# A change to a kernel

A Trainium2 kernel in raw Bass. Each change is traced through the code before it is run; then its result is given, and at the end why.

## The inputs

From the reference program:

~~~python
D_MODEL = 1024
BATCH = 1
SEQ = 256
DEPTH = 1
CHUNK = 64
D_POOL = D_MODEL // 2
POOL_WINDOWS = (2, 4, 8, 16)
POOL_GROUPS = len(POOL_WINDOWS)
POOL_GROUP_DIM = D_POOL // POOL_GROUPS
D_CONV = D_MODEL // 2
CONV_WIDTH = 3
D_IN = D_POOL + 3 * D_CONV + 2 * D_MODEL
N_KEYS = 128
N_EXPERTS = N_KEYS * N_KEYS
PEER_HEADS = 8
PEER_QUERY_DIM = 256
PEER_HALF = PEER_QUERY_DIM // 2
PEER_TOPK = 16
PEER_TOKEN_BLOCK = 128
RMS_EPS = 1e-6
A_HEADS = 8
A_HEAD_DIM = 128
IDX_HEADS = 8
IDX_DIM = 64
TOPK_MAX = 256
Q_BLOCK = 128
REL_BUCKETS = 32
REL_MAX_DIST = 128
B_HEADS = 8
B_HEAD_DIM = D_MODEL // B_HEADS
B_CHUNK = 64
C_HEADS = 4
C_QK_DIM = 256
C_V_DIM = 512
C_CHUNK = 128
N_GROUPS = 4
EXPERTS_PER_GROUP = 8
N_EXPERTS_2 = N_GROUPS * EXPERTS_PER_GROUP
EXPERT_TOPK = 2
D_EXPERT = 512
EPS = 1e-6
A_WIDTH = A_HEADS * A_HEAD_DIM
B_WIDTH = B_HEADS * B_HEAD_DIM
C_QK_WIDTH = C_HEADS * C_QK_DIM
C_V_WIDTH = C_HEADS * C_V_DIM
N_IN = sum(IN_SPLITS)
_drawn_inputs = setup_inputs
def setup_inputs(seed=0):
    out = dict(first_inputs(seed))
    for name, value in second_inputs(seed + 1).items():
        if name != "x":
            out[name + "_2"] = value
    return out
def setup_inputs(seed=0):
    import zlib
    import numpy as np
    out = dict(_drawn_inputs(seed))
    spreads = {}
    factors = {'pool_scale': 2.871,
     'rel_bias_2': 2.79,
     'norm2_g_2': 3.129,
     'hgrn_norm_g_2': 8.0,
     'router_group_b_2': 8.0,
     'router_expert_b_2': 8.0}
    for name, (base, spread) in spreads.items():
        noise = np.random.default_rng([zlib.crc32(name.encode()), seed]).standard_normal(out[name].shape)
        drawn = base * np.exp(spread * noise) if base else spread * noise
        out[name] = jnp.asarray(drawn.astype(out[name].dtype))
    for name, factor in factors.items():
        out[name] = (out[name] * factor).astype(out[name].dtype)
    return out
~~~

## The kernel

This version passes the check below. Parts that the changes do not touch are left out, as marked.

~~~python
from contextlib import ExitStack
import numpy as np
import concourse.bass as bass
from concourse import mybir
F32 = mybir.dt.float32
F32R = mybir.dt.float32r
U32 = mybir.dt.uint32
I32 = mybir.dt.int32
ALU = mybir.AluOpType
ACT = mybir.ActivationFunctionType
AX = mybir.AxisListType
P = 128
RING = 3
PARTS = 4
NGB = 9
CAP = 128
BIG = 3.0e38
# ... lines 18 to 20 left out
C_COS, C_SIN, C_DEC, C_INV, C_OH = 144, 400, 656, 1680, 2704
C_MOE = 2704 + 640
C_END = C_MOE + 384
class Queue:
# ... lines 25 to 27 left out
    def wait(self, *tokens):
        for t in tokens:
            if not t:
                continue
            if isinstance(t, list):
                self.wait(*t)
                continue
            sem, value = t
            if self.met.get(sem.name, 0) < value:
                self.met[sem.name] = value
                self.ops.append(lambda e, s=sem, v=value: e.wait_ge(s, v))
    def last(self):
        return (self.sem, self.count) if self.count else None
    def do(self, fn, *tokens):
        if self.linked:
            self.wait(self.last())
        self.wait(*tokens)
        self.count += 1
        self.ops.append(lambda e: fn(e).then_inc(self.sem, 1))
        return (self.sem, self.count)
    def plain(self, fn, *tokens):
        self.wait(*tokens)
        self.ops.append(fn)
    def dma(self, group, fn, *tokens):
        self.wait(*tokens)
        group.count += 16
        self.ops.append(lambda e: fn(e).then_inc(group.sem, 16))
        return (group.sem, group.count)
# ... lines 56 to 58 left out
class Chunk:
    def __init__(self, n, src, cols, sems):
        self.n, self.src, self.cols, self.slot = n, src, cols, n % RING
        self.tok = (sems[n % RING], 16 * (n // RING + 1))
        self.done = None
class Bank:
    def __init__(self, ap):
        self.ap, self.free = ap, None
class Part:
    def __init__(self, chunk, view, last, eng):
        self.chunk, self.view, self.last, self.eng = chunk, view, last, eng
class Splitter:
    def __init__(self, T, A, chunk, bufs):
        self.T, self.A, self.chunk, self.bufs = T, A, chunk, bufs
        self.free = [None] * len(bufs)
        self.parts, self.taken, self.made = [], 0, 0
    def expect(self, src, engines, cut):
        c = self.chunk(src)
        c.done = []
        for q in range(4):
            if cut == "cols":
                v = c.ap.rearrange("p (k n) -> p k n", k=8)[:, :, q * 128:q * 128 + 128]
# ... lines 81 to 92 stand in the diff
        hi, lo = self.bufs[i]
        if p.view.ndim == 3:
            hi, lo = (t.rearrange("p (k n) -> p k n", k=8) for t in (hi, lo))
        p.hi, p.lo = hi, lo
        a = self.A.do(lambda e: e.activation(hi, p.view, ACT.Copy), p.chunk.tok, self.free[i])
        p.tok = p.eng.do(lambda e: e.tensor_tensor(lo, p.view, hi.bitcast(F32), ALU.subtract), a, p.chunk.tok,
                         self.free[i])
        p.chunk.done = [a, p.tok] + p.chunk.done[:3]
    def give(self, p, token):
        self.free[self.parts.index(p) % PARTS] = token
def free_dims(ap, *dims):
    return bass.AP(tensor=ap.tensor, offset=ap.offset, ap=[list(ap.ap[0])] + [list(d) for d in dims])
def build(nc, a, out):
    ctx = ExitStack()
    with ctx:
# ... lines 108 to 113 left out
        grow = [sb(f"g{i}", 1024) for i in range(4)]
        cid = sb("cid", 144)
# ... lines 116 to 118 left out
        rr_d = nc.dram_tensor("rr_scratch", [8, 512], F32, kind="Internal").ap()
        ring_sems = [sem(f"s_ring{i}") for i in range(RING)]
        V = Queue(sem("s_dve"), True)
        A = Queue(sem("s_act"), True)
        G = Queue(sem("s_pool"), True)
        T = Queue(sem("s_pe"), False)
        def group(name):
            return Group(sem("d_" + name))
        chunks = []
        def chunk(src, cols=4096):
            c = Chunk(len(chunks), src, cols, ring_sems)
            chunks.append(c)
            c.ap = ring[c.slot][:, 0:cols]
            return c
        usable = list(range(8))
        turn = [0]
        def bank():
            b = banks[usable[turn[0] % len(usable)]]
            turn[0] += 1
            return b
        scopes = [ExitStack()]
        names = [0]
        def ar(n, dt=F32):
            names[0] += 1
            return scopes[-1].enter_context(nc.sbuf_tensor(f"t{names[0]}", [P, n], dt))[:, :]
        def inner():
            scopes.append(ExitStack())
        def leave():
            scopes.pop().close()
        def barrier():
            toks = [q.last() for q in (T, A, V, G)]
            for q in (T, A, V, G):
                q.wait(*toks)
            return toks
        def split_bufs():
            return [(ar(1024, F32R), ar(1024, F32R)) for _ in range(PARTS)]
        def r3(ap, n):
            return ap.rearrange("p (a b) -> p a b", a=n)
        def mm(o, l, r, start, stop):
            return lambda e: e.matmul(o, l, r, start=start, stop=stop)
# ... lines 159 to 167 stand in the diff
        pgw = ar(512)
        invc = ar(1024)
        pcs = ar(4)
        cvw = ar(12)
        A.dma(g_c, lambda e: e.dma_start(pgw, a["pgw"]))
# ... lines 173 to 181 stand in the diff
        row_load(A, g_c, 2, a["g_final"])
        A.dma(g_c, lambda e: e.dma_start(cs, a["c_2"]))
        c_tok = A.dma(g_c, lambda e: e.dma_start(adab[0:12, :], a["ada_b_2"].rearrange("o (n c) -> (o n) c", n=12)))
        def rmsnorm(src, g, dst, junk, cols, *toks, tiles=(0, 1)):
            first, end = tiles[0], tiles[-1] + 1
            ss, (ms, sq, r, t) = st[:, 0:2], (st[:, 2 * i + first:2 * i + end] for i in range(1, 5))
            for tt in tiles:
                s = A.do(lambda e, tt=tt: e.activation(junk, src[:, tt, :], ACT.Square,
                                                       accum_out=ss[:, tt:tt + 1]), *toks)
            m = V.do(lambda e: e.tensor_scalar(ms, ss[:, first:end], 1.0 / cols, 1e-6, ALU.mult, ALU.add), s)
            s = A.do(lambda e: e.activation(sq, ms, ACT.Sqrt), m)
            inv_sqrt(r, sq, ms, t, s)
            for tt in tiles:
                k = V.do(lambda e, tt=tt: e.scalar_tensor_tensor(
                    out=dst[:, tt, :], in0=src[:, tt, :], scalar=st[:, 6 + tt:7 + tt], in1=g,
                    op0=ALU.mult, op1=ALU.mult), *toks)
            return k
# ... lines 199 to 204 left out
        def copy_out(n, dst, src, *toks):
            if n % 2:
                return A.do(lambda e: e.activation(dst, src, ACT.Copy), *toks)
            return V.do(lambda e: e.tensor_copy(dst, src), *toks)
# ... lines 209 to 243 left out
        def proj_t(sp, rhs, evac, *toks):
            xh, xl = rhs
            for half in range(2):
                b = bank()
                for j in range(2):
                    p = sp.take()
                    o = b.ap[:, j * 256:j * 256 + 256]
                    for k in range(8):
                        T.plain(mm(o, p.lo[:, k, :], xh[:, k, :], k == 0, False), p.tok, b.free, *toks)
                    for k in range(8):
                        T.plain(mm(o, p.hi[:, k, :], xl[:, k, :], False, False))
                    for k in range(8):
                        f = mm(o, p.hi[:, k, :], xh[:, k, :], False, k == 7)
                        if k == 7:
                            t = T.do(f)
                        else:
                            T.plain(f)
                    sp.give(p, t)
                    if j == 1:
                        b.free = evac(half, b.ap, t)
                    yield
        def proj_n(sp, lhs, evac, *toks):
            xh, xl = lhs
            bs = [bank(), bank()]
            for q in range(4):
                p = sp.take()
                ts = []
                for tt in range(2):
                    rows = slice(tt * 128, tt * 128 + 128)
# ... lines 273 to 281 left out
                sp.give(p, ts[1])
                if q == 3:
                    for tt in range(2):
                        bs[tt].free = evac(tt, bs[tt].ap, ts[tt])
                yield
# ... lines 287 to 304 stand in the diff
        pf_f = ar(1024)
        pp = [r3(ar(n * 272), n) for n in (4, 4, 3, 2, 1)]
        cu = r3(ar(4 * 258), 4)
        zb, zv, aT, bT = (r3(ar(1024), 4) for _ in range(4))
        pf, cy = r3(pf_f, 4), zv
        mT = r3(ar(2048), 8)
        tmp = r3(ar(512), 2)
        sp = Splitter(T, A, chunk, split_bufs())
# ... lines 313 to 327 left out
        c_wo = []
        for n in range(2):
            c_wo.append(chunk(a["w_out"][n]))
            ada_chunk()
# ... lines 332 to 338 stand in the diff
        t_om = [None, None]
        def modulation():
# ... lines 341 to 374 left out
        for name, dst, off in (("p", pp[0], 16), ("c", cu, 2), ("b", zb, 0), ("v", zv, 0)):
            def evac(half, ps, t, dst=dst, off=off, name=name):
                k = copy_out(1, dst[:, 2 * half:2 * half + 2, off:off + 256], r3(ps, 2), t)
                pre.setdefault(name, []).append(k)
                return k
# ... lines 380 to 390 left out
        for half in range(2):
# ... lines 392 to 418 left out
                    def evac(half, ps, t, n=n):
                        k = A.do(lambda e: e.activation(dst[:, 4 * n + 2 * half:4 * n + 2 * half + 2, :], r3(ps, 2),
                                                        ACT.Sigmoid), t, free)
                        got.append(k)
                        return k
# ... lines 424 to 442 left out
        t_m = None
        for br, (c, rhs, toks) in enumerate(((c_wbp, aT, t_a), (c_wbc, bT, t_b))):
# ... lines 445 to 447 left out
            for q in range(4):
                t, t_m = branch(c.tok, tmp,
                                lambda blk, w=w, rhs=rhs: [(w[:, k, blk * 128:blk * 128 + 128], rhs[:, k, :])
                                                           for k in range(4)],
                                (2 * q, 2 * q + 1), sg[:, 2 * q:2 * q + 2, :], t_sg[q],
                                2 * q, br == 0, toks)
# ... lines 454 to 466 stand in the diff
        barrier()
        leave()
        inner()
        hN = r3(hold, 2)
        idx_u = ar(256).bitcast(U32)
        wts = ar(256)
        act = ar(256)
        S_f = ar(2 * 16 * 128)
        S = S_f.rearrange("p (t h k) -> p t h k", t=2, h=16)
        S2 = ar(256)
        tops = ar(512).rearrange("p (t h k) -> p t h k", t=2, h=16)
        topi = ar(512).bitcast(U32).rearrange("p (t h k) -> p t h k", t=2, h=16)
        topf = ar(512).rearrange("p (t h k) -> p t h k", t=2, h=16)
        cand = ar(2048)
        oh = cand
        junk = cand[:, 0:1024]
        fs = ar(256)
        fp = ar(256).bitcast(U32)
        fa = ar(256).bitcast(U32)
        faf = ar(256)
        ab = [ar(256) for _ in range(2)]
        sm = ar(64)
        qT_f = ar(4096)
# ... lines 490 to 533 stand in the diff
            def top16(src, tmp, vals, idx, *toks):
                v(lambda e: e.max(vals[:, 0:8], src), *toks)
                v(lambda e: e.max_index(idx[:, 0:8], vals[:, 0:8], src))
# ... lines 537 to 585 stand in the diff
        k1 = row_load(A, g_r[1], 1, mod_d[1, :], t_h2, t_md)
        t_sh = row_load(A, g_r[3], 3, mod_d[0, :], t_md)
# ... lines 588 to 592 left out
        def finish(tt):
            rmsnorm(x, grow[2][:, :], x, junk, 1024, V.last(), tiles=(tt,))
# ... lines 595 to 601 stand in the diff
            s = ng[0] % NGB
# ... lines 603 to 609 stand in the diff
                gather(col)
                s, t = got[col]
                V.do(lambda e, s=s, col=col, hN=hN: e.tensor_tensor_reduce(
# ... lines 613 to 636 stand in the diff
        inner()
        hT = (r3(ar(2048, F32R), 8), r3(ar(2048, F32R), 8))
        mT = r3(ar(2048), 8)
        sg = r3(hold, 8)
        rel = ar(512)
        tmp = r3(rel, 2)
        sp = Splitter(T, A, chunk, split_bufs())
        def run_t(dst, n, toks_out, fn=ACT.Copy):
            def evac(half, ps, t):
                d = dst[:, 4 * n + 2 * half:4 * n + 2 * half + 2, :]
                k = A.do(lambda e: e.activation(d, r3(ps, 2), fn), t)
                toks_out.append(k)
                return k
            return proj_t(sp, hT, evac, ht)
        def run_n(dst, n, toks_out):
            def evac(tt, ps, t):
                d = dst[:, tt, n * 512:n * 512 + 512]
                k = A.do(lambda e: e.activation(d, ps, ACT.Copy), t)
                toks_out.append(k)
                return k
            return proj_n(sp, hT, evac, ht)
        def run_silu(dst, toks_out, free, fix=None):
            def evac(tt, ps, t):
                d = dst[tt]
                k = A.do(lambda e: e.activation(d, ps, ACT.Sigmoid), t, free)
                k = V.do(lambda e: e.tensor_tensor(d, d, ps, ALU.mult), k)
                k2 = V.do(lambda e: e.tensor_tensor(r3(d, 4), r3(d, 4), fix, ALU.mult)) if fix is not None else k
                toks_out.append(k2)
                return k
# ... lines 666 to 702 left out
        toks = [T.last(), A.last(), V.last(), G.last()]
# ... lines 704 to 716 left out
        m8 = ar(8)
        mx = ar(48)
# ... lines 719 to 743 stand in the diff
                t_rev = A.dma(g_rev, lambda e, tt=tt, n=n, h=h: e.dma_start(
                    bias[tt][:, h, :], bass.AP(tensor=rr_d.tensor, offset=h * 512 + 128 - tt * 128,
                                               ap=[[1, 128], [1, n]])), t_rr)
# ... lines 747 to 761 left out
        A.do(lambda e, b=b: e.activation(ikE[0:64, :], b.ap[0:64, 0:256], ACT.Copy), t, z1)
        b.free = t_ik = A.do(lambda e, b=b: e.activation(ikO[64:128, :], b.ap[64:128, 0:256], ACT.Copy), t, z2)
        b = bank()
        for tt in range(2):
            o = b.ap[:, tt * 8:tt * 8 + 8]
            for k in range(8):
                xs = slice(tt * 128, tt * 128 + 128)
# ... lines 769 to 775 left out
        b.free = t_iw = V.do(lambda e, b=b: e.tensor_scalar(iw, r3(b.ap[:, 0:16], 2), IDX_SCALE, None, ALU.mult), t)
        for tt in range(2):
# ... lines 778 to 808 left out
        for n in range(2):
            go(run_t(aq, n, t_aq))
        t_bias = []
        for tt in range(2):
            hs = 4 >> tt
# ... lines 814 to 820 stand in the diff
        av = r3(ar(2048), 2)
        for n in range(2):
            go(run_t(ak, n, t_aq))
        for tt in range(2):
# ... lines 825 to 848 left out
        for tt in range(2):
# ... lines 850 to 860 left out
        for tt in range(2):
# ... lines 862 to 888 left out
        t_m = merge(raw["a"], oaT, 8, True, t_oa, t_sg)
        toks = barrier()
        leave()
        inner()
        bq, bk, bb, E, Gt = (ar(2048) for _ in range(5))
# ... lines 894 to 909 left out
        G.do(lambda e, E=E: e.memset(E, 1.0))
# ... lines 911 to 921 left out
        V.do(lambda e, bk=bk: e.tensor_tensor(b3(bk), b3(bk), om_b, ALU.mult), t_bf)
        V.do(lambda e, bk=bk: e.tensor_tensor(b3(bk), b3(bk), lb_b, ALU.add))
        t_f = V.do(lambda e, bl=bl, bk=bk: e.tensor_scalar(bl, bk, 2.0 ** -63, None, ALU.max))
        V.do(lambda e, bk=bk: e.tensor_scalar(bk, bk, -1.0, 1.0, ALU.mult, ALU.add))
# ... lines 926 to 993 left out
        V.do(lambda e, E=E, Gt=Gt, bk=bk: e.tensor_tensor(hv(Gt, 0), hv(E, 0), hv(bk, 0), ALU.mult), k, t_mm)
# ... lines 995 to 1012 left out
        for tt in range(2):
# ... lines 1014 to 1028 left out
        V.do(lambda e, sqj=sqj, bq=bq: e.tensor_tensor(sqj, bq, bq, ALU.mult), t_on)
        h_ss, h_ms, h_sq, h_r, h_t = (sst[:, 16 * i:16 * i + 16] for i in range(5))
        V.do(lambda e, sqj=sqj: e.tensor_reduce(h_ss, r3(sqj, 16), AX.X, ALU.add))
        t_e = V.do(lambda e: e.tensor_scalar(h_ms, h_ss, 1.0 / 128, 1e-6, ALU.mult, ALU.add))
        for _ in filler:
# ... lines 1034 to 1036 left out
        V.do(lambda e, bq=bq: e.tensor_tensor(r3(bq, 16), r3(bq, 16), free_dims(h_r, [1, 16], [0, 128]), ALU.mult))
# ... lines 1038 to 1040 left out
        t_m = merge(raw["b"], obT, 8, False, t_ob, t_sg)
        toks = barrier()
        leave()
        inner()
        cq, ck_ = ar(2048), ar(2048)
# ... lines 1046 to 1061 left out
        for src in (cq, ck_):
# ... lines 1063 to 1133 left out
        t_m = merge(raw["c"], ocT, 16, False, t_oc, t_sg)
        hN = r3(hold, 2)
        for tt in range(2):
# ... lines 1137 to 1153 left out
        toks = barrier()
        leave()
        inner()
        hT = r3(ar(2048), 8)
        junk = ar(1024)
# ... lines 1159 to 1161 left out
        sc4 = ar(96)
        s8 = ar(200)
# ... lines 1164 to 1174 left out
        bufs = split_bufs()
        yg = [ar(1024) for _ in range(2)]
        ytmp = ar(512)
        ctx.callback(leave)
        ctx.callback(leave)
        g_o = group("moe")
        A.dma(g_o, lambda e: e.dma_start(rw, a["rw"]), toks)
# ... lines 1182 to 1187 stand in the diff
            for k in range(8):
                f = mm(b.ap[:, tt * 36:tt * 36 + 36], hT[:, k, tt * 128:tt * 128 + 128], rw3[:, k, :], k == 0, k == 7)
# ... lines 1190 to 1194 left out
        b.free = V.do(lambda e, b=b: e.tensor_tensor(lg3, r3(b.ap[:, 0:72], 2), free_dims(rbb, [0, 2], [1, 36]), ALU.add), t, t_go)
        gl = lg3[:, :, 0:4]
        vv = lambda o, n: free_dims(sc4[:, o:o + 1], [n, 2], [1, n])
        vb = lambda o, n: free_dims(sc4[:, o:o + 1], [1, 2], [0, n])
# ... lines 1199 to 1211 stand in the diff
        T.plain(mm(b.ap[:, 4:8], ones, sc4[:, 16:20], True, False))
        T.plain(mm(b.ap[:, 4:8], tri, sc4[:, 20:24], False, True))
        T.plain(mm(b.ap[:, 8:12], ones, sc4[:, 16:20], True, False))
        t = T.do(mm(b.ap[:, 8:12], ones, sc4[:, 20:24], False, True))
        V.do(lambda e, b=b: e.tensor_scalar(pos[:, 0:8], b.ap[:, 0:8], 1.0, None, ALU.add), t)
        V.do(lambda e: e.tensor_tensor(pos[:, 0:8], pos[:, 0:8], sc4[:, 16:24], ALU.mult))
        V.do(lambda e: e.tensor_scalar(pos[:, 0:8], pos[:, 0:8], -1.0, None, ALU.add))
# ... lines 1219 to 1252 stand in the diff
                        sel[:, tt * 512 + g * 128:tt * 512 + g * 128 + 128], cm[:, 0:128], float(first),
                        pos[:, 4 * tt + g:4 * tt + g + 1], ALU.add, ALU.is_equal), t_go, T.last())
            if CAP < 128:
                t_sel = V.do(lambda e: e.memset(sel.rearrange("p (a b) -> p a b", b=128)[:, :, CAP:128], 0.0))
            t_xg = []
            for k in range(8):
                b = bank()
                T.plain(mm(b.ap[:, :], hN[:, 0, k * 128:k * 128 + 128], sel[:, 0:512], True, False), b.free, t_sel, t_hn)
                t = T.do(mm(b.ap[:, :], hN[:, 1, k * 128:k * 128 + 128], sel[:, 512:1024], False, True))
                q = A.do(lambda e, k=k, b=b: e.activation(xg[0][:, k, :], b.ap, ACT.Copy), t)
# ... lines 1263 to 1276 stand in the diff
                        f = mm(b.ap[:, g * 8:g * 8 + 8], sel[:, tt * 512 + g * 128:tt * 512 + g * 128 + 128],
                               s8[:, 80 + 8 * tt:88 + 8 * tt], tt == 0, tt == 1)
# ... lines 1279 to 1294 left out
            def up(ex, between):
                g = ex // 8
                hb, sb_ = hge[ex % 2], sgb[ex % 2]
                got = []
                rows = slice(g * 128, g * 128 + 128)
# ... lines 1300 to 1333 left out
                b.free = done["hT", ex] = V.do(lambda e, b=b: e.tensor_tensor(
                    hl, r3(b.ap, 4), hh.bitcast(F32), ALU.subtract), k, done.get(("d", ex - 2)))
# ... lines 1336 to 1359 left out
            def back(g):
                for tt in range(2):
                    for n in range(2):
# ... lines 1363 to 1366 left out
                        xs = x[:, tt, n * 512:n * 512 + 512]
# ... lines 1368 to 1371 left out
            for ex in range(32):
                if ex < 31:
                    up(ex + 1, lambda: turned(ex))
                else:
                    turned(ex)
                down(ex)
# ... lines 1378 to 1384 stand in the diff
            T2, V2, A2 = (Queue(sem(f"s_{n}{p}"), n != "pe") for n in ("pe", "dve", "act"))
            for q in (T2, V2, A2):
                q.wait(*marks)
            sems2 = [sem(f"s_ring{i}_{p}") for i in range(RING)]
            more = []
            def chunk2(src, more=more, sems2=sems2):
                c = Chunk(len(more), src, 4096, sems2)
                more.append(c)
                c.ap = ring[c.slot][:, :]
                return c
# ... lines 1395 to 1401 stand in the diff
                q.wait(T2.last(), V2.last(), A2.last())
            rest.append((p, T2, V2, A2, more, marks))
            for q, q2 in ((T, T2), (V, V2), (A, A2)):
                q.ops.append((p, q2.ops))
# ... lines 1406 to 1409 left out
        A.wait(t_out)
# ... lines 1411 to 1420 left out
        def load(e, cs, before):
            for c in cs:
                if c.n >= RING:
                    done = cs[c.n - RING].done
                    for t in (done if isinstance(done, list) else [done]):
                        e.wait_ge(*t)
                elif before:
                    for t in before:
                        e.wait_ge(*t)
# ... lines 1430 to 1436 stand in the diff
                    load(e, more, marks)
        @block.tensor
        def _(e):
            run(e, T.ops)
        @block.vector
        def _(e):
            run(e, V.ops)
        @block.scalar
        def _(e):
            run(e, A.ops)
        @block.gpsimd
        def _(e):
# ... lines 1449 to 1485 left out
    def cols(w, cw=512):
# ... lines 1487 to 1493 left out
    aq, ak, av, iq, ik, iw, bq, bf, bi, bg, cq, ck, cv, cg, ga, gb, gc = (
        w2[:, offs[n]:offs[n + 1]] for n in range(17))
# ... lines 1496 to 1498 left out
    cst, masks = constants()
# ... lines 1500 to 1533 left out
~~~

## The check

Each version is built for the chip and then run in the instruction-level simulator with its race detector on. The run must end, and the outputs must be finite and agree with the reference within bounds. A version can fail by a data race, a semaphore race, a deadlock, NaN or inf, wrong values, a read of memory that it has not written, or a refusal by the build. The simulator fills memory that was never written with NaN and refuses most reads of bytes that still belong to an earlier tile.

## Change 1, to the kernel above

~~~diff
--- before.py
+++ after.py
@@ -81,12 +81,14 @@
             else:
                 v = c.ap[:, q * 1024:q * 1024 + 1024]
             self.parts.append(Part(c, v, q == 3, engines[q % len(engines)]))
+    def ahead(self, n):
+        while self.made < min(n, len(self.parts)):
+            self.split(self.made)
+            self.made += 1
     def take(self):
         n = self.taken
         self.taken += 1
-        while self.made < min(n + PARTS, len(self.parts)):
-            self.split(self.made)
-            self.made += 1
+        self.ahead(n + PARTS)
         return self.parts[n]
     def split(self, n):
         p, i = self.parts[n], n % PARTS
@@ -159,9 +161,12 @@
         x = r3(x_t[:, :], 2)
         ident = cid[:, C_ID:C_ID + 128]
         iota = cid[:, C_IOTA:C_IOTA + 16]
-        g_c = group("const")
-        A.dma(g_c, lambda e: e.dma_start(x, a["x"].rearrange("b (t p) d -> p (b t) d", p=P)))
-        A.dma(g_c, lambda e: e.dma_start(cid[:, :], a["cst"][:, 0:144]))
+        g_c, g_x = group("const"), group("x")
+        A.dma(g_x, lambda e: e.dma_start(x, a["x"].rearrange("b (t p) d -> p (b t) d", p=P)))
+        A.dma(g_x, lambda e: e.dma_start(cid[:, :], a["cst"][:, 0:144]))
+        def row_load(q, grp, i, src, *toks):
+            return q.dma(grp, lambda e: e.dma_start(grow[i][:, :], src.partition_broadcast(P)), *toks)
+        t_x0 = row_load(A, g_x, 0, a["g_mix"][0, :])
         inner()
         hold = ar(2048)
         inner()
@@ -173,9 +178,6 @@
         A.dma(g_c, lambda e: e.dma_start(invc, a["cst"][:, C_INV:C_INV + 1024]))
         A.dma(g_c, lambda e: e.dma_start(pcs, a["pcs"]))
         A.dma(g_c, lambda e: e.dma_start(cvw, a["cvw"]))
-        def row_load(q, grp, i, src, *toks):
-            return q.dma(grp, lambda e: e.dma_start(grow[i][:, :], src.partition_broadcast(P)), *toks)
-        row_load(A, g_c, 0, a["g_mix"][0, :])
         row_load(A, g_c, 1, a["g_ffn"][0, :])
         cs, csg, one = ar(8), ar(8), ar(1)
         adab = ar(512)
@@ -287,18 +289,6 @@
         def go(gen, beside=lambda: None):
             for _ in gen:
                 beside()
-        def proj_n32(c, lhs, nk, evac, *toks):
-            w = r3(c.ap, nk)
-            for tt in range(2):
-                b = bank()
-                for k in range(nk):
-                    f = mm(b.ap, lhs[:, k, tt * 128:tt * 128 + 128], w[:, k, :], k == 0, k == nk - 1)
-                    if k == nk - 1:
-                        t = T.do(f)
-                    else:
-                        T.plain(f, c.tok, b.free, *toks)
-                b.free = evac(tt, b.ap, t)
-            c.done = t
         hT = (r3(ar(2048, F32R), 8), r3(ar(2048, F32R), 8))
         hN_f = ar(2048)
         hN = r3(hN_f, 2)
@@ -332,7 +322,7 @@
         t_ones = G.do(lambda e: e.memset(one, 1.0))
         z1 = G.do(lambda e: e.memset(pp[0][:, :, 0:16], 0.0))
         z2 = G.do(lambda e: e.memset(cu[:, :, 0:2], 0.0))
-        ht = transposes_split(hN, hT[0], hT[1], 8, rmsnorm(x, grow[0][:, :], hN, pf_f, 1024, c_tok))
+        ht = transposes_split(hN, hT[0], hT[1], 8, rmsnorm(x, grow[0][:, :], hN, pf_f, 1024, t_x0))
         k = A.do(lambda e: e.activation(csg, cs, ACT.Sigmoid), c_tok)
         t_cs = V.do(lambda e: e.tensor_tensor(csg, csg, cs, ALU.mult), k)
         g_md = [group(f"mod{i}") for i in range(2)]
@@ -454,13 +444,19 @@
                 if br:
                     pour(4)
             c.done = t
-        def add_x(tt, n):
-            def f(ps, t):
-                return V.do(lambda e: e.tensor_tensor(x[:, tt, n * 512:n * 512 + 512],
-                                                      x[:, tt, n * 512:n * 512 + 512], ps, ALU.add), t)
-            return f
-        for n in range(2):
-            proj_n32(c_wo[n], mT, 8, lambda tt, ps, t, n=n: add_x(tt, n)(ps, t), t_m)
+        for tt in range(2):
+            for n in range(2):
+                b = bank()
+                w = r3(c_wo[n].ap, 8)
+                for k in range(8):
+                    f = mm(b.ap, mT[:, k, tt * 128:tt * 128 + 128], w[:, k, :], k == 0, k == 7)
+                    if k == 7:
+                        c_wo[n].done = t = T.do(f)
+                    else:
+                        T.plain(f, c_wo[n].tok, b.free, t_m)
+                xs = x[:, tt, n * 512:n * 512 + 512]
+                b.free = V.do(lambda e, b=b, xs=xs: e.tensor_tensor(xs, xs, b.ap, ALU.add), t)
+            t_h2 = rmsnorm(x, grow[1][:, :], r3(hold, 2), pf_f, 1024, V.last(), tiles=(tt,))
             pour(8)
         pour(100)
         t_md = list(t_om)
@@ -490,44 +486,27 @@
         qT = r3(qT_f, 16)
         inner()
         hT = (r3(ar(2048, F32R), 8), r3(ar(2048, F32R), 8))
+        rb, ohb, rrs = ar(8), ar(512), ar(512)
         sp = Splitter(T, A, chunk, split_bufs())
+        sk_f = ar(2048)
         for n in range(4):
-            sp.expect(a["w_q"][n], [G, V], "cols")
+            sp.expect(a["w_q"][n], [G], "cols")
+        g_rr, g_rb, g_sk = group("rr"), group("rb"), group("sk")
+        t_sk = A.dma(g_sk, lambda e: e.dma_start(sk_f, a["skT"]))
+        A.dma(g_rb, lambda e: e.dma_start(rb[0:32, :], a["rel_bias_2"]))
+        t_rb = A.dma(g_rb, lambda e: e.dma_start(ohb, a["cst"][:, C_OH:C_OH + 512]))
         gbs = [group(f"gb{i}") for i in range(NGB)]
-        t_h2 = rmsnorm(x, grow[1][:, :], hN, junk, 1024)
         ht = transposes_split(hN, hT[0], hT[1], 8, t_h2)
-        t_q = []
-        for n in range(4):
-            def evac(half, ps, t, n=n):
-                k = copy_out(half, qT[:, 4 * n + 2 * half:4 * n + 2 * half + 2, :], r3(ps, 2), t)
-                t_q.append(k)
-                return k
-            go(proj_t(sp, hT, evac, ht))
-        c = chunk(a["skT"], 2048)
-        sk = r3(c.ap, 16)
-        t_s = {}
-        for tt in range(2):
-            for q in range(4):
-                b = bank()
-                for j in range(4):
-                    hp = 4 * q + j
-                    f = mm(b.ap[:, j * 128:j * 128 + 128], qT[:, hp, tt * 128:tt * 128 + 128], sk[:, hp, :], True, True)
-                    if j == 3:
-                        t = T.do(f)
-                    else:
-                        T.plain(f, c.tok, b.free, t_q)
-                t_s[tt, q] = b.free = A.do(lambda e, tt=tt, q=q, b=b: e.activation(
-                    S[:, tt, 4 * q:4 * q + 4, :], r3(b.ap[:, :], 4), ACT.Copy), t)
-        c.done = t_qT = t
-        leave()
-        gb = [qT_f[:, 0:2048], qT_f[:, 2048:4096], S_f[:, 0:2048]] + [ar(2048) for _ in range(NGB - 3)]
         def bc(ap2, off, *dims):
             return free_dims(ap2[:, off:off + 1], *dims)
         flat = lambda ap: ap.rearrange("p t h k -> p (t h k)")
         tops_f, topi_f, topf_f = flat(tops), flat(topi), flat(topf)
         t_idx = {}
-        def picks(tt):
-            o, fr = tt * 256, slice(tt * 128, tt * 128 + 128)
+        def picks(tt, q):
+            o, first = tt * 256 + 64 * q, tt * 128 + 32 * q
+            fr = slice(first, first + 32)
+            cq = cand[:, 512 * q:512 * q + 512]
+            grid = free_dims(cq, [256, 2], [16, 16], [1, 16])
             steps = []
             def v(fn, *toks):
                 steps.append(lambda: V.do(fn, *toks))
@@ -537,49 +516,81 @@
                 v(lambda e: e.match_replace(tmp, vals[:, 0:8], src, -BIG))
                 v(lambda e: e.max(vals[:, 8:16], tmp))
                 v(lambda e: e.max_index(idx[:, 8:16], vals[:, 8:16], tmp))
-            for hp in range(16):
-                top16(S[:, tt, hp, :], S2[:, 0:128], tops[:, tt, hp, :], topi[:, tt, hp, :], t_s[tt, hp // 4])
-            v(lambda e: e.tensor_copy(topf_f[:, o:o + 256], topi_f[:, o:o + 256]))
-            v(lambda e: e.tensor_tensor(
-                free_dims(cand, [256, 8], [16, 16], [1, 16]),
-                bc(tops_f, o, [32, 8], [1, 16], [0, 16]),
-                bc(tops_f, o + 16, [32, 8], [0, 16], [1, 16]), ALU.add))
-            for h in range(8):
-                f0 = tt * 128 + h * 16
-                top16(cand[:, h * 256:h * 256 + 256], S2, fs[:, f0:f0 + 16], fp[:, f0:f0 + 16])
+            for hp in range(4 * q, 4 * q + 4):
+                top16(S[:, tt, hp, :], S2[:, 0:128], tops[:, tt, hp, :], topi[:, tt, hp, :], t_s[tt, q])
+            v(lambda e: e.tensor_copy(topf_f[:, o:o + 64], topi_f[:, o:o + 64]))
+            v(lambda e: e.tensor_tensor(grid, bc(tops_f, o, [32, 2], [1, 16], [0, 16]),
+                                        bc(tops_f, o + 16, [32, 2], [0, 16], [1, 16]), ALU.add))
+            for h in range(2):
+                f0 = first + h * 16
+                top16(cq[:, h * 256:h * 256 + 256], S2, fs[:, f0:f0 + 16], fp[:, f0:f0 + 16])
             for half in range(2):
                 if half == 0:
                     v(lambda e: e.tensor_scalar(fa[:, fr], fp[:, fr], 4, None, ALU.logical_shift_right))
                 else:
                     v(lambda e: e.tensor_scalar(fa[:, fr], fp[:, fr], 15, None, ALU.bitwise_and))
                 v(lambda e: e.tensor_copy(faf[:, fr], fa[:, fr]))
-                v(lambda e: e.tensor_tensor(
-                    free_dims(oh, [256, 8], [16, 16], [1, 16]),
-                    bc(faf, tt * 128, [16, 8], [1, 16], [0, 16]),
-                    bc(iota, 0, [0, 8], [0, 16], [1, 16]), ALU.is_equal), c_tok)
+                v(lambda e: e.tensor_tensor(grid, bc(faf, first, [16, 2], [1, 16], [0, 16]),
+                                            bc(iota, 0, [0, 2], [0, 16], [1, 16]), ALU.is_equal), c_tok)
                 v(lambda e, half=half: e.tensor_tensor(
-                    free_dims(oh, [256, 8], [16, 16], [1, 16]),
-                    free_dims(oh, [256, 8], [16, 16], [1, 16]),
-                    bc(topf_f, o + 16 * half, [32, 8], [0, 16], [1, 16]), ALU.mult))
-                v(lambda e, half=half: e.tensor_reduce(
-                    ab[half][:, fr], free_dims(oh, [16, 128], [1, 16]), AX.X, ALU.add))
+                    grid, grid, bc(topf_f, o + 16 * half, [32, 2], [0, 16], [1, 16]), ALU.mult))
+                v(lambda e, half=half: e.tensor_reduce(ab[half][:, fr], free_dims(cq, [16, 32], [1, 16]), AX.X, ALU.add))
             v(lambda e: e.scalar_tensor_tensor(out=ab[0][:, fr], in0=ab[0][:, fr], scalar=128.0, in1=ab[1][:, fr],
                                                op0=ALU.mult, op1=ALU.add))
             def index():
-                t_idx[tt] = V.do(lambda e: e.tensor_copy(idx_u[:, fr], ab[0][:, fr]))
+                t_idx[tt, q] = V.do(lambda e: e.tensor_copy(idx_u[:, fr], ab[0][:, fr]))
             steps.append(index)
+            return steps
+        def softmax(tt):
+            fr = slice(tt * 128, tt * 128 + 128)
             w3, f3 = r3(wts[:, fr], 8), r3(fs[:, fr], 8)
             s0 = 32 * tt
-            v(lambda e: e.tensor_tensor(w3, f3, free_dims(fs[:, tt * 128:tt * 128 + 1], [16, 8], [0, 16]), ALU.subtract))
-            def expo():
-                k = A.do(lambda e: e.activation(wts[:, fr], wts[:, fr], ACT.Exp), V.last())
-                V.do(lambda e: e.tensor_reduce(sm[:, s0:s0 + 8], w3, AX.X, ALU.add), k)
-            steps.append(expo)
-            v(lambda e: e.reciprocal(sm[:, s0 + 8:s0 + 16], sm[:, s0:s0 + 8]))
-            v(lambda e: e.tensor_tensor(w3, w3, free_dims(sm[:, s0 + 8:s0 + 9], [1, 8], [0, 16]), ALU.mult))
-            return steps
-        for step in picks(0):
+            t = V.do(lambda e: e.tensor_tensor(w3, f3, free_dims(fs[:, tt * 128:tt * 128 + 1], [16, 8], [0, 16]),
+                                               ALU.subtract))
+            k = A.do(lambda e: e.activation(wts[:, fr], wts[:, fr], ACT.Exp), t)
+            V.do(lambda e: e.tensor_reduce(sm[:, s0:s0 + 8], w3, AX.X, ALU.add), k)
+            V.do(lambda e: e.reciprocal(sm[:, s0 + 8:s0 + 16], sm[:, s0:s0 + 8]))
+            V.do(lambda e: e.tensor_tensor(w3, w3, free_dims(sm[:, s0 + 8:s0 + 9], [1, 8], [0, 16]), ALU.mult))
+        t_q, t_s = {}, {}
+        sk = r3(sk_f, 16)
+        def scores(q):
+            for tt in range(2):
+                b = bank()
+                for j in range(4):
+                    hp = 4 * q + j
+                    f = mm(b.ap[:, j * 128:j * 128 + 128], qT[:, hp, tt * 128:tt * 128 + 128], sk[:, hp, :], True, True)
+                    if j == 3:
+                        t = T.do(f)
+                    else:
+                        T.plain(f, t_sk, b.free, t_q[q])
+                t_s[tt, q] = b.free = A.do(lambda e, tt=tt, b=b: e.activation(
+                    S[:, tt, 4 * q:4 * q + 4, :], r3(b.ap, 4), ACT.Copy), t)
+        now = []
+        for n in range(4):
+            t_q[n] = []
+            def evac(half, ps, t, n=n):
+                k = A.do(lambda e: e.activation(qT[:, 4 * n + 2 * half:4 * n + 2 * half + 2, :], r3(ps, 2), ACT.Copy), t)
+                t_q[n].append(k)
+                return k
+            for part, _ in enumerate(proj_t(sp, hT, evac, ht)):
+                if n and part == 0:
+                    scores(n - 1)
+                    now += picks(0, n - 1)
+                for step in now[:16]:
+                    step()
+                now = now[16:]
+        scores(3)
+        t_qT = T.last()
+        for step in now + picks(0, 3):
             step()
+        softmax(0)
+        b = bank()
+        t = T.do(mm(b.ap[0:8, :], rb[0:32, :], ohb[0:32, :], True, True), t_rb, b.free)
+        b.free = t_bt = A.do(lambda e, b=b: e.activation(rrs[0:8, :], b.ap[0:8, :], ACT.Copy), t)
+        t_rr = A.dma(g_rr, lambda e: e.dma_start(rr_d, rrs[0:8, :]), b.free)
+        leave()
+        gb = [qT_f[:, 0:2048], qT_f[:, 2048:4096], S_f[:, 0:2048]] + [ar(2048) for _ in range(NGB - 3)]
+        diag = [ar(128) for _ in range(4)]
         t_S0 = V.last()
         g_r = [group(f"row{i}") for i in range(4)]
         k0 = row_load(A, g_r[0], 0, a["norm1_g_2"][0, :], t_h2)
@@ -595,7 +606,7 @@
             rmsnorm(x, grow[1][:, :], hN, junk, 1024, V.last(), tiles=(tt,))
             rows = hN[:, tt, :]
             return V.do(lambda e: e.tensor_tensor(rows, rows, grow[3][:, :], ALU.add), t_sh)
-        gfree = [t_qT, t_qT, t_S0] + [t_qT] * (NGB - 3)
+        gfree = [[t_qT], [t_qT], [t_S0]] + [[t_qT, t_rr]] * (NGB - 3)
         ng = [0]
         got = {}
         def gather(col):
@@ -603,7 +614,7 @@
             ng[0] += 1
             t = G.dma(gbs[s], lambda e: e.indirect_dma_start(
                 out=gb[s], out_offset=None, in_=a["expert_uv"],
-                in_offset=bass.IndirectOffsetOnAxis(ap=idx_u[:, col:col + 1], axis=0)), t_idx[col // 128], gfree[s])
+                in_offset=bass.IndirectOffsetOnAxis(ap=idx_u[:, col:col + 1], axis=0)), t_idx[col // 128, col % 128 // 32], gfree[s])
             got[col] = (s, t)
         def dots(c0):
             for col in range(c0, c0 + 2):
@@ -613,24 +624,33 @@
                     out=gb[s][:, 0:1024], in0=gb[s][:, 0:1024], in1=hN[:, col // 128, :], scale=1.0, scalar=0.0,
                     op0=ALU.mult, op1=ALU.add, accum_out=act[:, col:col + 1]), t)
             got["act", c0] = A.do(lambda e: e.activation(act[:, c0:c0 + 2], act[:, c0:c0 + 2], ACT.Gelu), V.last())
-        later = picks(1)
+        def add_picks(tt):
+            for n in range(2):
+                xs, b = x[:, tt, n * 512:n * 512 + 512], sums[tt][n]
+                b.free = V.do(lambda e, b=b, xs=xs: e.tensor_tensor(xs, xs, b.ap, ALU.add), T.last())
+        sums = [[bank(), bank()] for _ in range(2)]
+        free = {bk: bk.free for bks in sums for bk in bks}
+        later = [step for q in range(4) for step in picks(1, q)] + [lambda: softmax(1)]
         n_later = len(later)
+        t_dg = [t_rr] * 4
         dots(0)
         for c0 in range(0, 256, 2):
             while later and len(later) > n_later - n_later * (c0 + 2) // 120:
                 later.pop(0)()
             if c0 + 2 < 256:
                 dots(c0 + 2)
-            V.do(lambda e, c0=c0: e.tensor_tensor(wts[:, c0:c0 + 2], wts[:, c0:c0 + 2], act[:, c0:c0 + 2], ALU.mult),
-                 got["act", c0])
+            k = V.do(lambda e, c0=c0: e.tensor_tensor(wts[:, c0:c0 + 2], wts[:, c0:c0 + 2], act[:, c0:c0 + 2], ALU.mult),
+                     got["act", c0])
             for col in range(c0, c0 + 2):
-                s = got[col][0]
-                gfree[s] = V.do(lambda e, s=s, col=col: e.scalar_tensor_tensor(
-                    out=x[:, col // 128, :], in0=gb[s][:, 1024:2048], scalar=wts[:, col:col + 1],
-                    in1=x[:, col // 128, :], op0=ALU.mult, op1=ALU.add))
-            if c0 == 126:
-                finish(0)
-        t_hold = finish(1)
+                s, i, tt = got[col][0], col % 4, col // 128
+                d = A.do(lambda e, i=i, col=col: e.activation(diag[i], ident, ACT.Copy, scale=wts[:, col:col + 1]),
+                         k, t_dg[i])
+                T.plain(mm(sums[tt][0].ap, diag[i], gb[s][:, 1024:1536], col % 128 == 0, col % 128 == 127),
+                        d, [free[bk] for bk in sums[tt]])
+                gfree[s] = t_dg[i] = T.do(mm(sums[tt][1].ap, diag[i], gb[s][:, 1536:2048], col % 128 == 0, col % 128 == 127))
+            if c0 % 128 == 126:
+                add_picks(c0 // 128)
+                t_hold = finish(c0 // 128)
         w2 = a["w_in_2"]
         barrier()
         leave()
@@ -719,25 +739,16 @@
         inner()
         wsm = ar(8 * 136)
         wsh, wsl = ar(8 * 136, F32R), ar(8 * 136, F32R)
-        rb = ar(8)
-        ohb = ar(640)
-        rrs = ar(512)
+        flip = ar(128)
         g_a = group("att")
         A.dma(g_a, lambda e: e.dma_start(wsm, a["w_small"]), toks)
-        A.dma(g_a, lambda e: e.dma_start(rb[0:32, :], a["rel_bias_2"]))
-        t_ga = A.dma(g_a, lambda e: e.dma_start(ohb, a["cst"][:, C_OH:C_OH + 640]))
+        t_ga = A.dma(g_a, lambda e: e.dma_start(flip, a["cst"][:, C_OH + 512:C_OH + 640]))
         ht = transposes_split(r3(hold, 2), hT[0], hT[1], 8, t_hold)
         z1 = G.do(lambda e: e.memset(ikE, 0.0))
         z2 = G.do(lambda e: e.memset(ikO, 0.0))
-        b = bank()
-        t = T.do(mm(b.ap[0:8, :], rb[0:32, :], ohb[0:32, 0:512], True, True), t_ga, b.free)
-        b.free = A.do(lambda e, b=b: e.activation(rrs[0:8, :], b.ap[0:8, :], ACT.Copy), t)
-        g_rr = group("rr")
         g_rev = group("rev")
-        t_rr = A.dma(g_rr, lambda e: e.dma_start(rr_d, rrs[0:8, :]), b.free)
         k = A.do(lambda e: e.activation(wsh, wsm, ACT.Copy), t_ga)
         t_ws = V.do(lambda e: e.tensor_tensor(wsl, wsm, wsh.bitcast(F32), ALU.subtract), k)
-        A.wait(t_rr)
         for tt in range(2):
             n = 128 * (tt + 1)
             for h in range(8):
@@ -814,7 +825,7 @@
             for hq in range(8 // hs):
                 b = bank()
                 bs = bias[tt][:, hq * hs:hq * hs + hs, :]
-                t = T.do(mm(b.ap[:, :], ohb[:, 512:640], bs, True, True), t_rev, b.free)
+                t = T.do(mm(b.ap[:, :], flip, bs, True, True), t_rev, t_ga, b.free)
                 b.free = A.do(lambda e, b=b, bs=bs, hs=hs: e.activation(bs, r3(b.ap[:, :], hs), ACT.Copy), t)
         t_bias = b.free
         leave()
@@ -1182,6 +1193,14 @@
         A.dma(g_o, lambda e: e.dma_start(cm, a["cst"][:, C_MOE:C_MOE + 384]))
         t_go = A.dma(g_o, lambda e: e.dma_start(rbb, a["rb"][0, :].partition_broadcast(P)))
         ht = transposes(hN, hT, 8, t_hn)
+        def weights(T, A, chunk, engines, at_first):
+            sp = Splitter(T, A, chunk, bufs)
+            for src, ex in ([("eg", 0), ("eu", 0)] + [(src, ex + (src != "ed")) for ex in range(32)
+                                                      for src in ("eg", "eu", "ed") if ex + (src != "ed") < 32]):
+                sp.expect(a[src][ex], engines if sp.parts else at_first, "rows")
+            sp.ahead(PARTS)
+            return sp
+        sp = weights(T, A, chunk, [V], [G])
         b = bank()
         rw3 = r3(rw, 8)
         for tt in range(2):
@@ -1199,13 +1218,15 @@
         gsum, gp = sc4[:, 2:4], sc4[:, 4:6]
         eqg, ohg = vv(8, 4), vv(16, 4)
         def first_one(dst, src, mx_o, n, tmp_o):
-            V.do(lambda e: e.tensor_reduce(sc4[:, mx_o:mx_o + 2], src, AX.X, ALU.max))
-            V.do(lambda e: e.tensor_tensor(dst, src, vb(mx_o, n), ALU.is_equal))
             rank = free_dims(iota[:, 0:1], [0, 2], [1, n])
-            V.do(lambda e: e.scalar_tensor_tensor(out=dst, in0=rank, scalar=-16.0, in1=dst, op0=ALU.add, op1=ALU.mult))
-            V.do(lambda e: e.tensor_reduce(sc4[:, tmp_o:tmp_o + 2], dst, AX.X, ALU.min))
-            return V.do(lambda e: e.tensor_tensor(dst, dst, vb(tmp_o, n), ALU.is_equal))
-        t_oh = first_one(ohg, gl, 0, 4, 24)
+            return [lambda fn=fn: V.do(fn) for fn in (
+                lambda e: e.tensor_reduce(sc4[:, mx_o:mx_o + 2], src, AX.X, ALU.max),
+                lambda e: e.tensor_tensor(dst, src, vb(mx_o, n), ALU.is_equal),
+                lambda e: e.scalar_tensor_tensor(out=dst, in0=rank, scalar=-16.0, in1=dst, op0=ALU.add, op1=ALU.mult),
+                lambda e: e.tensor_reduce(sc4[:, tmp_o:tmp_o + 2], dst, AX.X, ALU.min),
+                lambda e: e.tensor_tensor(dst, dst, vb(tmp_o, n), ALU.is_equal))]
+        for step in first_one(ohg, gl, 0, 4, 24):
+            t_oh = step()
         b = bank()
         tri, ones = cm[:, 128:256], cm[:, 256:384]
         T.plain(mm(b.ap[:, 0:4], tri, sc4[:, 16:20], True, True), b.free, t_oh, t_go)
@@ -1219,34 +1240,45 @@
         b.free = V.do(lambda e, b=b: e.tensor_reduce(cnt[:, 0:1], b.ap[:, 8:12], AX.X, ALU.max))
         t_many = V.do(lambda e: e.tensor_copy(many, cnt[:, 0:1]))
         def gating():
-            V.do(lambda e: e.tensor_tensor(eqg, gl, vb(0, 4), ALU.subtract))
-            k = A.do(lambda e: e.activation(sc4[:, 8:16], sc4[:, 8:16], ACT.Exp), V.last())
-            V.do(lambda e: e.tensor_reduce(gsum, eqg, AX.X, ALU.add), k)
-            V.do(lambda e: e.reciprocal(gp, gsum))
+            steps = []
+            def v(fn):
+                steps.append(lambda: V.do(fn))
+            def expo(d):
+                def f():
+                    k = A.do(lambda e: e.activation(d, d, ACT.Exp), V.last())
+                    V.wait(k)
+                steps.append(f)
+            v(lambda e: e.tensor_tensor(eqg, gl, vb(0, 4), ALU.subtract))
+            expo(sc4[:, 8:16])
+            v(lambda e: e.tensor_reduce(gsum, eqg, AX.X, ALU.add))
+            v(lambda e: e.reciprocal(gp, gsum))
             el = free_dims(lg[:, 4:5], [36, 2], [1, 8], [8, 4])
             prod = s8[:, 0:64]
-            V.do(lambda e: e.tensor_tensor(free_dims(prod, [32, 2], [4, 8], [1, 4]), el,
+            v(lambda e: e.tensor_tensor(free_dims(prod, [32, 2], [4, 8], [1, 4]), el,
                                            free_dims(sc4[:, 16:17], [4, 2], [0, 8], [1, 4]), ALU.mult))
             ing = r3(s8[:, 64:80], 2)
-            V.do(lambda e: e.tensor_reduce(s8[:, 64:80], free_dims(prod, [4, 16], [1, 4]), AX.X, ALU.add))
+            v(lambda e: e.tensor_reduce(s8[:, 64:80], free_dims(prod, [4, 16], [1, 4]), AX.X, ALU.add))
             oh1, oh2, in2 = r3(s8[:, 80:96], 2), r3(s8[:, 96:112], 2), r3(s8[:, 112:128], 2)
-            first_one(oh1, ing, 26, 8, 28)
-            V.do(lambda e: e.scalar_tensor_tensor(out=in2, in0=oh1, scalar=-BIG, in1=ing, op0=ALU.mult, op1=ALU.add))
-            first_one(oh2, in2, 30, 8, 32)
+            steps += first_one(oh1, ing, 26, 8, 28)
+            v(lambda e: e.scalar_tensor_tensor(out=in2, in0=oh1, scalar=-BIG, in1=ing, op0=ALU.mult, op1=ALU.add))
+            steps += first_one(oh2, in2, 30, 8, 32)
             gex, den, w1 = sc4[:, 34:36], sc4[:, 36:38], sc4[:, 38:40]
-            k = V.do(lambda e: e.tensor_tensor(gex, sc4[:, 30:32], sc4[:, 26:28], ALU.subtract))
-            k = A.do(lambda e: e.activation(gex, gex, ACT.Exp), k)
-            V.do(lambda e: e.tensor_scalar(den, gex, 1.0, None, ALU.add), k)
-            V.do(lambda e: e.reciprocal(w1, den))
-            V.do(lambda e: e.tensor_tensor(w1, w1, gp, ALU.mult))
-            V.do(lambda e: e.tensor_tensor(gex, gex, w1, ALU.mult))
-            V.do(lambda e: e.tensor_tensor(oh1, oh1, vb(38, 8), ALU.mult))
-            V.do(lambda e: e.tensor_tensor(oh2, oh2, vb(34, 8), ALU.mult))
-            return V.do(lambda e: e.tensor_tensor(oh1, oh1, oh2, ALU.add))
+            v(lambda e: e.tensor_tensor(gex, sc4[:, 30:32], sc4[:, 26:28], ALU.subtract))
+            expo(gex)
+            v(lambda e: e.tensor_scalar(den, gex, 1.0, None, ALU.add))
+            v(lambda e: e.reciprocal(w1, den))
+            v(lambda e: e.tensor_tensor(w1, w1, gp, ALU.mult))
+            v(lambda e: e.tensor_tensor(gex, gex, w1, ALU.mult))
+            v(lambda e: e.tensor_tensor(oh1, oh1, vb(38, 8), ALU.mult))
+            v(lambda e: e.tensor_tensor(oh2, oh2, vb(34, 8), ALU.mult))
+            v(lambda e: e.tensor_tensor(oh1, oh1, oh2, ALU.add))
+            return steps
         y = [[banks[4], banks[5]], [banks[6], banks[7]]]
         usable[:] = [0, 1, 2, 3]
         t_gate = []
-        def experts(T, V, A, chunk, first, engines):
+        gate_steps = gating()
+        def experts(T, V, A, sp, first):
+            done = {}
             for g in range(4):
                 for tt in range(2):
                     t_sel = V.do(lambda e, g=g, tt=tt: e.tensor_scalar(
@@ -1263,14 +1295,14 @@
                 b.free = V.do(lambda e, k=k, b=b: e.tensor_tensor(xg[1][:, k, :], b.ap, xg[0][:, k, :].bitcast(F32),
                                                                   ALU.subtract), q)
                 t_xg.append(b.free)
-            done = {}
-            sp = Splitter(T, A, chunk, bufs)
-            for src, ex in ([("eg", 0), ("eu", 0)] + [(src, ex + (src != "ed")) for ex in range(32)
-                                                      for src in ("eg", "eu", "ed") if ex + (src != "ed") < 32]):
-                sp.expect(a[src][ex], engines, "rows")
+                for step in gate_steps[:7]:
+                    step()
+                del gate_steps[:7]
+            if not t_gate:
+                for step in gate_steps:
+                    step()
+                t_gate.append(V.last())
             def places():
-                if not t_gate:
-                    t_gate.append(gating())
                 b = bank()
                 for g in range(4):
                     for tt in range(2):
@@ -1378,7 +1410,7 @@
                 if ex % 8 == 1 and ex > 8:
                     back(ex // 8 - 1)
             back(3)
-        experts(T, V, A, chunk, 0, [V])
+        experts(T, V, A, sp, 0)
         rest = []
         for p in range(1, 256 // CAP):
             marks = [q.last() for q in (T, V, A, G)]
@@ -1395,7 +1427,7 @@
             frees = [(b, b.free) for b in banks]
             for b in banks:
                 b.free = None
-            experts(T2, V2, A2, chunk2, p * CAP, [V2])
+            experts(T2, V2, A2, weights(T2, A2, chunk2, [V2], [V2]), p * CAP)
             for b, f in frees:
                 b.free = f
             for q in (T2, V2, A2):
@@ -1430,7 +1462,7 @@
                 e.dma_start(ring[c.slot][:, 0:c.cols], c.src).then_inc(c.tok[0], 16)
         @block.sync
         def _(e):
-            load(e, chunks, None)
+            load(e, chunks, [t_x0])
             for p, _, _, _, more, marks in rest:
                 e.wait_ge(*t_many)
                 with e.If(e.value_load(many[0:1, 0:1], min_val=0, max_val=256) > p * CAP):
~~~

### Trace

1. The hunks in order.
- `Splitter` gains `ahead(n)`, and `take` calls it.
- `g_x` now carries `x`, `cid` and `grow[0]`; its token is `t_x0`. `proj_n32` is removed. The first `rmsnorm` waits `t_x0`.
- The `w_out` loop is nested tt-outer, with a per-tile `rmsnorm` into `hold`.
- In the query scope, `rb`, `ohb`, `rrs` and `sk_f` are added, w_q splits go to `[G]` only, and picks run per quarter.
- The weighted expert sum moves to PE through `diag[0..3]` and four `sums` banks.
- Attention gets `flip`; `rr_d` is written earlier.
- MoE builds its splitter early through `weights`; gating becomes a step list; sync loads wait `t_x0`.

2. `ahead`. `take` for n=0 makes parts 0..3; n=1 makes part 4 in buffer 0 after `give(0)` set `free[0]`. Calling `ahead(4)` early makes the same four parts, with `free` None. The count agrees with the old loop.

3. `g_x`. Three DMAs give 48, and only the last token is waited, so no partial value is used. Could `grow[1]` be read before it lands, now that the first norm skips `c_tok`? `A.do(... csg, cs ..., c_tok)` waits the whole `g_c` group, and V waits that `k` for `t_cs`, long before the second norm. `ident` and `iota` ride `g_x`, which A waited before its first norm and V followed through `s`.

4. `w_out` loop. For tt=0, n=0 and 1 read both chunks; tt=1 reads both again. `c_wo[n].done` is overwritten, so it ends at the tt=1 token, the later read. With RING=3 and creation order wo0 (n), ada (n+1), wo1 (n+2), ada (n+3), loading n+3 now waits the end of tt=1's wo0 matmuls, and loading wo1 waits chunk n-1. Does a `pour(8)` after tt=0 ask T for chunk n+3, or is n-1 an ada chunk not yet poured? Either would be a cycle on T. If a step is one of the eight of an ada chunk, `pour(4)` four times in `br` 1 eats two chunks and the first `pour(8)` eats n+1, which needs only n-2. `modulation` and `pour` are left out, so alignment is undecided; no printed line shows a cycle.

5. The norm there: tile tt starts after `V.last()`, the add of half 1, so both halves of `x[:, tt]` are summed. `tiles=(0,)` gives `r` = `st[:, 6:7]`, matching `scalar=st[:, 6 + tt:7 + tt]`; tile 1 gives `st[:, 7:8]`. `junk` is `pf_f`, 1024 wide, still in scope; its earlier consumers precede the T results that V waited. `hold` is written by V, and `transposes_split(hN, ..., t_h2)` waits the last.

6. Space in the query scope. Inner floats are hT 4096, rb 8, ohb 512, rrs 512, bufs 8192, sk_f 2048: 15,368, or 61,472 bytes. Outer floats are 14,400, or 57,600 bytes. The ring is 49,152, `x` 8,192, `grow` 16,384, `cid` 576 and `hold` 8,192. The sum is 201,568 against about 212,800 usable (about 208 KiB in the Trainium skill's SBUF page). Remaining: about 11,200 bytes for unseen small tiles such as `st`. It fits unless those are larger than their uses suggest.

7. Query loop. `proj_t` yields four times a chunk. At n=1, part 0, `scores(0)` runs: `t_q[0]` has both evacuations, and the bank held by the generator is not handed out again within the two `bank()` calls. `picks(0,0)` reads `t_s[0,0]`, set just before. After n=3, `scores(3)` and `picks(0,3)` finish. `sk_f` is loaded after the barrier that A waits; T waits `t_sk`. w_q splits no longer use V, so V waiting for scores cannot hold back a split that T needs.

8. Quarter indices. For tt=1, q=3: `o` = 448, `first` = 224; `tops_f` 448..511 is hp 12..15; head stride 32 over 2 heads; `fr` is 224..255. `cq` is `cand[:, 1536:2048]`, two 256 grids. The reduce gives 32 outputs from `[16, 32],[1, 16]`. `idx_u` columns 224..255 are waited as `t_idx[1, 3]`, and column 255 gives `127 // 32` = 3. The maxima `max_index` yields are relative to each 256 block, as the shifts need.

9. Buffer reuse after `leave`. `gb[3..8]` take 12,288 floats over hT, rb, ohb, rrs and most bufs; `diag` sits at 12,288..12,799, still in bufs. Can G gather over `rrs` while the DMA reads it? `[t_qT, t_rr]` covers it; `rb` and `ohb` were read by the matmul that `b.free`, then `t_rr`, follows. `diag` starts with `t_dg = [t_rr] * 4`. `gb[2]` is S of tt=0 only, waited by `t_S0`; tt=1 scores lie at 2048..4095.

10. Expert loop. At c0=0, columns 0 and 1 use `diag[0]`, `diag[1]`, start=True at column 0. Column 4 rewrites `diag[0]` only after `t_dg[0]`, the second matmul of column 0; PE matmuls complete in program order per the TensorE page, so that token covers the plain matmul too. `gfree[s]` is the same token; its chain d, k, GELU, dots also covers V's write of `gb[s][:, 0:1024]`. Column 9 returns to slot 0 with column 0 already issued. At 126, stop=True at column 127, then `add_picks(0)` waits `T.last()`. The four accumulators are distinct banks and no `bank()` call occurs inside the printed loop, so `first_mm` bits do not clash.

11. `later`. At c0=118 the bound is n_later − n_later = 0, so everything, `softmax(1)` included, is issued before `dots(128)` at c0=126 asks `t_idx[1, 0]`. `finish(0)` uses `cand` as junk after those picks, behind `V.last()`. It overwrites `hN[:, 0, :]`, whose dots are already on V.

12. Attention. `rr_d` is written under `t_rr`, and every `t_rev` read names `t_rr`, so removing `A.wait(t_rr)` loses nothing. `flip` is columns 512..639 of the old `ohb`; T waits `t_ga` (32, both DMAs).

13. MoE. `weights` issues four G splits after the barrier that G waited; later parts go to V with `free` holding T's token. Steps in `gating` run in order; `expo` waits `V.last()`, then V waits A, so no cycle. Does seven steps per k leave any for `places`? Eight batches allow 56, above the list's length, so the batches empty it before `t_gate`. Gating does not write `sc4[:, 16:24]`. In the second pass `t_gate` is set, and V2's early splits stand behind `marks`.

14. Weighing. The riskiest new accesses are gathers and `diag` over the freed query scope, closed by `[[t_qT, t_rr]]` and `t_dg = [t_rr] * 4`. What remains open is the alignment of `pour(8)` with the two held `w_out` chunks, a possible deadlock that the unseen generator decides, and the 11 KB of space. The printed lines show no failure, so a pass is forecast.

Verdict before the run: it passes the check (chance of passing: 72 in 100).

### Result

The version passed the check.

## Why change 1 passed

A near version deadlocked:

~~~text
DeadlockException: Deadlock detected!
simulate(): machine quiescent with 53 timeline(s) still parked — deadlock:
  core 0 I-13576: parked on SemWait { wait: SyncWait { sync_type: semaphore, id: 104, ant_name: Some("s_act"), wait_mode: sem_ge_imm, wait_value: Some(99), wait_reg: None }, receive_overhead_ns: 7 }
  core 0 I-139: parked on SemWait { wait: SyncWait { sync_type: semaphore, id: 106, ant_name: Some("s_pe"), wait_mode: sem_ge_imm, wait_value: Some(90), wait_reg: None }, receive_overhead_ns: 0 }
[cut]
~~~

From that version to this one:

~~~diff
--- before.py
+++ after.py
@@ -489,8 +489,9 @@
         rb, ohb, rrs = ar(8), ar(512), ar(512)
         sp = Splitter(T, A, chunk, split_bufs())
-        c_sk = chunk(a["skT"], 2048)
+        sk_f = ar(2048)
         for n in range(4):
             sp.expect(a["w_q"][n], [G], "cols")
-        g_rr, g_rb = group("rr"), group("rb")
+        g_rr, g_rb, g_sk = group("rr"), group("rb"), group("sk")
+        t_sk = A.dma(g_sk, lambda e: e.dma_start(sk_f, a["skT"]))
         A.dma(g_rb, lambda e: e.dma_start(rb[0:32, :], a["rel_bias_2"]))
         t_rb = A.dma(g_rb, lambda e: e.dma_start(ohb, a["cst"][:, C_OH:C_OH + 512]))
@@ -552,5 +553,5 @@
             V.do(lambda e: e.tensor_tensor(w3, w3, free_dims(sm[:, s0 + 8:s0 + 9], [1, 8], [0, 16]), ALU.mult))
         t_q, t_s = {}, {}
-        sk = r3(c_sk.ap, 16)
+        sk = r3(sk_f, 16)
         def scores(q):
             for tt in range(2):
@@ -560,7 +561,7 @@
                     f = mm(b.ap[:, j * 128:j * 128 + 128], qT[:, hp, tt * 128:tt * 128 + 128], sk[:, hp, :], True, True)
                     if j == 3:
-                        c_sk.done = t = T.do(f)
+                        t = T.do(f)
                     else:
-                        T.plain(f, c_sk.tok, b.free, t_q[q])
+                        T.plain(f, t_sk, b.free, t_q[q])
                 t_s[tt, q] = b.free = A.do(lambda e, tt=tt, b=b: e.activation(
                     S[:, tt, 4 * q:4 * q + 4, :], r3(b.ap, 4), ACT.Copy), t)
@@ -580,5 +581,5 @@
                 now = now[16:]
         scores(3)
-        t_qT = c_sk.done
+        t_qT = T.last()
         for step in now + picks(0, 3):
             step()
~~~

The change makes the scores run between the `w_q` projections, so `skT` must stay readable from `scores(0)` to `scores(3)`. With `RING = 3`, a chunk that lives so long must not have its slot reloaded for a `w_q` chunk that T needs before `scores(3)`.

The near version took it as a chunk before the four `w_q` chunks. Call it n; `w_q[2]` is then n+3, in the same slot. `load` waits for `cs[c.n - RING].done`, and `load` runs after all building, so it sees the last `c_sk.done`, the token of `scores(3)`. That token needs `t_q[3]` and stands on T behind the `w_q[2]` matmuls, which need the splits of `w_q[2]`, which need its load. The cycle is certain. The message shows waits on `s_pe` (90) and `s_act` (99); the first is likely the load, the second something behind it. The message does not name the pair.

The passing version closes this with `sk_f = ar(2048)` and `t_sk` on its own group: no ring slot is held, and each `w_q` chunk is released by its own splits. In the kernel before the change, `chunk(a["skT"], 2048)` came after all four `w_q` projections, so its long hold blocked none of them.

The rule, a slot is reloaded only after its earlier chunk's `done`, comes from the code.

On a chip. No chip run of this version is shown, and a pass in the simulator leaves that open.

The trace in hindsight. The forecast was right. Step 7 comes nearest to deciding it: `sk_f` is loaded on its own token after the barrier, and T waits `t_sk`. It does not say that the tile's long life would deadlock the ring; the trace tests ring holding only for `w_out`, in step 4. The counts hold: 15,368 and 14,400 floats, 201,568 bytes, about 11,200 left; `gb[3..8]` 12,288 floats. Step 4 rests on left-out lines: "eats two chunks" guesses at `pour`. Step 5's remark on earlier consumers of `pf_f` also rests partly on left-out lines. The pass settles step 4's doubt about a cycle and step 6's about space for this build.

To carry over. When a change interleaves the use of a ring-loaded tile with later loads from the same ring, count the chunks between its load and its last reader; if a reload of its slot feeds work queued before that reader, it deadlocks.
